# A change to a kernel

A Trainium2 kernel in Tile for eight cores. Each change is traced through the code before it is run; then its result is given, and at the end why.

## The inputs

From the reference program:

~~~python
D_MODEL = 1024
BATCH = 1
SEQ = 128
DEPTH = 2
DEC_BATCH = 1
DEC_SEQ = 1024
PAST_LEN = 256
GRID_W = 64
N_MIXERS = 2
N_GLA_LAYERS = (DEPTH + N_MIXERS - 1) // N_MIXERS
N_FNET_LAYERS = DEPTH // N_MIXERS
GLA_HEADS = 4
GLA_QK = D_MODEL // 2
GLA_V = D_MODEL
GLA_DK = GLA_QK // GLA_HEADS
GLA_DV = GLA_V // GLA_HEADS
GATE_RANK = 16
GATE_TAU = 16.0
CHUNK = 64
GLA_IN = 2 * GLA_QK + 2 * GLA_V + 2 * GATE_RANK
FNET_GROUPS = 4
FNET_GW = D_MODEL // FNET_GROUPS
FFN_DIM = 2816
CONV_W = 3
EPS = 1e-6
kernel_name = "hybrid_gla_fnet_diffusion_step"
_drawn_inputs = setup_float32
def setup_float32(seed: int = 0) -> dict:
    key = jax.random.key(0)
    ks = jax.random.split(key, 24)
    f32 = jnp.float32
    nrm = lambda k, shape, s: jax.random.normal(k, shape, f32) * s
    D = D_MODEL
    return {
        'x_prompt': nrm(ks[0], (BATCH, SEQ, D), 1.0),
        'x_sample': nrm(ks[1], (DEC_BATCH, DEC_SEQ, D), 1.0),
        'state_gla': nrm(ks[2], (DEC_BATCH, N_GLA_LAYERS, 2, GLA_HEADS, GLA_DK, GLA_DV), 0.5),
        'c': nrm(ks[3], (DEC_BATCH, D), 1.0),
        'c_ctx': nrm(ks[4], (D,), 1.0),
        'norm_mix_g': 1.0 + nrm(ks[5], (DEPTH, D), 0.02),
        'norm_ffn_g': 1.0 + nrm(ks[6], (DEPTH, D), 0.02),
        'w_mod': nrm(ks[7], (DEPTH, D, 6 * D), 0.5 * D ** -0.5),
        'b_mod': nrm(ks[8], (DEPTH, 6 * D), 0.02),
        'gla_w_in': nrm(ks[9], (N_GLA_LAYERS, D, GLA_IN), D ** -0.5),
        'gla_w_g2': nrm(ks[10], (N_GLA_LAYERS, 2, GATE_RANK, GLA_QK), GATE_RANK ** -0.5),
        'gla_b_g': nrm(ks[11], (N_GLA_LAYERS, 2, GLA_QK), 0.1),
        'gla_norm_g': 1.0 + nrm(ks[12], (N_GLA_LAYERS, GLA_DV), 0.02),
        'gla_w_o': nrm(ks[13], (N_GLA_LAYERS, GLA_V, D), GLA_V ** -0.5),
        'fnet_w_in': nrm(ks[14], (N_FNET_LAYERS, D, D), D ** -0.5),
        'fnet_w_o': nrm(ks[15], (N_FNET_LAYERS, D, D), D ** -0.5),
        'ffn_w_up': nrm(ks[16], (DEPTH, D, 2 * FFN_DIM), D ** -0.5),
        'ffn_conv_w': nrm(ks[17], (DEPTH, CONV_W, FFN_DIM), CONV_W ** -0.5),
        'ffn_conv_b': nrm(ks[18], (DEPTH, FFN_DIM), 0.02),
        'ffn_w_down': nrm(ks[19], (DEPTH, FFN_DIM, D), FFN_DIM ** -0.5),
        'final_norm_g': 1.0 + nrm(ks[20], (D,), 0.02),
    }
def setup_float32(seed=0):
    import zlib
    import numpy as np
    out = dict(_drawn_inputs(seed))
    spreads = {}
    factors = {'state_gla': 8.0,
     'norm_ffn_g': 7.225,
     'gla_norm_g': 8.0,
     'ffn_conv_b': 8.0,
     'final_norm_g': 2.946}
    for name, (base, spread) in spreads.items():
        noise = np.random.default_rng([zlib.crc32(name.encode()), seed]).standard_normal(out[name].shape)
        drawn = base * np.exp(spread * noise) if base else spread * noise
        out[name] = __import__('jax').numpy.asarray(drawn.astype(out[name].dtype))
    for name, factor in factors.items():
        out[name] = (out[name] * factor).astype(out[name].dtype)
    return out
def setup_inputs():
    return {k: jnp.asarray(v).astype(jnp.bfloat16) for k, v in setup_float32(0).items()}
~~~

## The kernel

This version passes the check below. Parts that the changes do not touch are left out, as marked.

~~~python
import numpy as np
import ml_dtypes
from concourse import bass, mybir
BF = mybir.dt.bfloat16
F32 = mybir.dt.float32
OP = mybir.AluOpType
AF = mybir.ActivationFunctionType
AX = mybir.AxisListType
ALL = [list(range(8))]
C8 = ("core_a", "core_b", "hbm")
T = 144
FB = [(0, 128), (128, 128), (256, 96)]
def input_shard_spec():
    return {
        "x_prompt": (None, C8, None),
        "x_sample": (None, C8, None),
        "state_gla": (None, None, None, ("core_a", "core_b"), None, "hbm"),
        "c": (None, C8),
        "c_ctx": (C8,),
        "w_mod": (None, C8, None),
        "ffn_conv_w": (None, None, C8),
        "ffn_conv_b": (None, C8),
        "ffn_w_down": (None, C8, None),
    }
# ... lines 25 to 31 left out
    sb = ((p[:, None] >= np.arange(16)[None, :]) & (p[:, None] < 16)).astype(np.float64)
# ... lines 33 to 51 left out
def kernel(tc, ins, outs):
    nc = tc.nc
    V, S, P, G = nc.vector, nc.scalar, nc.tensor, nc.gpsimd
    ET = mybir.EngineType
# ... lines 56 to 59 left out
    SYNC = mybir.DependencyInfo(mybir.DependencyClass.Sync, mybir.DependencyReason.DATA)
    with tc.sbuf_pool(name="sb", bufs=1) as sp, tc.psum_pool(name="ps", bufs=8) as pp, \
            tc.manual_schedule(engines={ET.PE, ET.Activation, ET.DVE, ET.SP}):
        def sb(shape, dt=BF, name=None, tag=None, bufs=1):
            return sp.tile(shape, dt, name=name, tag=tag or name, bufs=bufs)
        def ps(dt=F32):
            return pp.tile([128, 512 if dt == F32 else 1024], dt, name="ps", tag="ps")
        def ld(out, in_, eng=None, after=None):
            i = (eng or nc.sync).dma_start(out=out, in_=in_)
            if after is not None:
                tc.add_manual_dep(i.ins, after.ins.name, SYNC)
            return i
        chain = []
        st = {}
        def ldc(out, in_, n=3):
            i = ld(out, in_, after=chain[-n] if len(chain) >= n else None)
            chain.append(i)
            return i
        def coll(dst, src, pat, kind):
            with tc.collective(replica_groups=ALL, shared_outs=[dst], sems=1) as cc:
                (recv,) = cc.sems
                inc = cc.remote_dma_broadcast_einops(dst, src, remote_sem=recv, **{kind: pat})
                cc.wait_inc(recv, inc, acquire=[dst])
        def a2a(dst, src):
            coll(dst, src, "R p S f -> S p R f", "rearrange")
        def ag(dst, src):
            coll(dst, src, "R p f -> S p R f", "repeat")
        def warm(n):
            if n <= 0:
                return
            p = ps()
            for _ in range(n):
                P.matmul(p[:, 0:512], cst[:, 128:256], cst[:, 0:512], start=True, stop=True)
        def TT(o, a, b, op):
            return V.tensor_tensor(o, a, b, op)
        NLE = "natural_log_exp_and_others"
        SIL = "silu_and_others"
# ... lines 97 to 103 left out
        wm0 = sb([128, 6144], BF, "wm0")
        wqk = sb([128, 8, 1056], BF, "wqk")
        wv = sb([128, 8, 1024], BF, "wv")
        wr = sb([128, 8, 1024], BF, "wr")
        wo = sb([128, 8, 1024], BF, "wo")
        w2 = sb([33, 1024], BF, "w2", tag="A")
        s0 = sb([128, 2, 128], BF, "s0")
        epst = sb([128, 1], F32, "epst")
# ... lines 112 to 147 left out
        MOD = sb([128, 96, 2], F32, "MOD")
        BM = sb([128, 128], F32, "BM")
        BM2 = sb([128, 64], F32, "BM2")
        mp = sb([128, 96, 2], F32, "mp")
        mall = sb([128, 8, 112], F32, "mall")
        def mods_part(b0, b1, w, cs):
            p = ps()
            for b in range(b0, b1):
                P.matmul(p[:, (b - b0) * 2:(b - b0) * 2 + 2], w[:, (b % 48) * 128 - cs:(b % 48) * 128 + 128 - cs], sc[:], start=True, stop=True)
            return V.tensor_copy(mp[:, b0:b1, :].rearrange("p a b -> p (a b)"), p[:, 0:(b1 - b0) * 2])
        def mods_ag(b0, b1):
            n = (b1 - b0) * 2
            ag(mall[:, :, 0:n], mp[:, b0:b1, :].rearrange("p a b -> p (a b)"))
        def mods_sum(b0, b1):
            n = (b1 - b0) * 2
            mv = MOD[:, b0:b1, :].rearrange("p a b -> p (a b)")
            V.tensor_reduce(mv, mall[:, :, 0:n].rearrange("p r f -> p f r"), AX.X, OP.add)
            TT(MOD[:, b0:b1, :], MOD[:, b0:b1, :], BM[:, b0:b1].unsqueeze(2).to_broadcast([128, b1 - b0, 2]), OP.add)
        ev = mods_part(0, 16, wm0, 0)
        mods_ag(0, 16)
        pt = ps(BF)
        P.transpose(pt[:, 0:128], vrows[:], ident)
        V.tensor_copy(BM[:], pt[:, 0:128])
        ld(wqk[:, :, 512:768], wiv[:, :, 512:768], after=ev)
        ldc(wqk[:, :, 768:1024], wiv[:, :, 768:1024])
        for o in (0, 256, 512, 768):
            ldc(wv[:, :, o:o + 256], wiv[:, :, 1024 + o:1280 + o])
        for o in (0, 256):
            ldc(wqk[:, :, o:o + 256], wiv[:, :, o:o + 256])
        ldc(s0[:], ins["state_gla"][0, 0, :, 0].rearrange("z k d -> k z d"))
        for o in (0, 256, 512, 768):
            ldc(wr[:, :, o:o + 256], wiv[:, :, 2048 + o:2304 + o])
        ld(vrows2[0:8, :], ins["final_norm_g"][:].rearrange("(b q) -> b q", q=128))
        ld(vrows2[8:10, :], ins["gla_norm_g"][0].rearrange("(b q) -> b q", q=128))
        ld(cwr[0:6, :], ins["ffn_conv_w"][:, :, :].rearrange("l t n -> (l t) n"))
        ld(cwr[6:8, :], ins["ffn_conv_b"][:, :])
        ldc(wm0[:, 2048:3584], ins["w_mod"][0, :, 2048:3584])
        ldc(wm0[:, 3584:5120], ins["w_mod"][0, :, 3584:5120])
        xT = sb([128, 8, T], F32, "xT")
        sq = sb([128, 8, T], BF, "sq")
        rs0 = sb([128, 2], F32, "rs0")
        xg0 = sb([16, 1024], BF, "xg0", tag="xg")
        sqf = sq[:].rearrange("p k t -> p (k t)")
        S.activation(sqf[:, 0:1024], xl[:], AF.Square, accum_out=ssq[:, 0:1])
        V.scalar_tensor_tensor(xg0[:], xc[:], 1.0, xc[:], OP.mult, OP.mult, accum_out=ssq[0:16, 1:2])
        S.activation(rs0[:], ssq[:], AF.Ln, bias=epst[:], scale=1.0 / 1024)
        S.activation(rs0[:], rs0[:], AF.Exp, scale=-0.5)
        xnl = sb([128, 1024], BF, "xnl", tag="act", bufs=3)
        xnc = sb([16, 1024], BF, "xnc", tag="RS")
        V.tensor_scalar(xnl[:], xl[:], rs0[:, 0:1], None, OP.mult)
        V.tensor_scalar(xnc[:], xc[:], rs0[0:16, 1:2], None, OP.mult)
        pn0, pn1, pnc = ps(BF), ps(BF), ps(BF)
        for k in range(8):
# ... lines 201 to 208 left out
        def rstd_of(sqv, w, out, n=1024.0):
            p = ps()
            for k in range(8):
                P.matmul(p[:, 0:w], ones, sqv[:, k, :], start=(k == 0), stop=(k == 7))
            S.activation(out, p[:, 0:w], AF.Ln, bias=epst[:], scale=1.0 / n)
            S.activation(out, out, AF.Exp, scale=-0.5)
        def gain(l, j, goff):
            g = sb([128, 8, 2], F32, f"G{l}{j}")
            b0 = l * 48 + (j + 1) * 8
            V.scalar_tensor_tensor(g[:], MOD[:, b0:b0 + 8, :], 1.0, BM[:, goff:goff + 8].unsqueeze(2).to_broadcast([128, 8, 2]), OP.add, OP.mult)
            b1 = l * 48 + j * 8
            return g, MOD[:, b1:b1 + 8, :]
        mods_sum(0, 16)
        g, bb = gain(0, 0, 96)
        hT = sb([128, 8, T], BF, "h")
# ... lines 224 to 229 left out
        def proj(w, c0, rhs, nb, evict, group=2, wd=T):
            for b in range(0, nb, group):
                p = ps()
                for i in range(group):
                    for k in range(8):
                        P.matmul(p[:, i * wd:(i + 1) * wd], w[:, k, c0 + (b + i) * 128:c0 + (b + i + 1) * 128], rhs(k), start=(k == 0), stop=(k == 7))
                evict(b, p)
# ... lines 237 to 244 left out
        PP = sb([128, 2, 4 * T + 1], F32, "PP", tag="u")
# ... lines 246 to 261 left out
        KS = G1[:, 1152:2176].rearrange("p (a t) -> p a t", a=8)
        kst = G1[:, 2176:3200].rearrange("p (a t) -> p a t", a=8)
        El = G1[:, 4224:5248].rearrange("p (a t) -> p a t", a=8)
        KSC = G1[:, 5248:5376].rearrange("p (a t) -> p a t", a=8)
# ... lines 266 to 270 left out
        D1, D2, Dd, Dl = DD1[:, 0], DD1[:, 1], DD2[:, 0], DD2[:, 1]
# ... lines 272 to 274 left out
        EAB = sb([128, 4, 8, 128], BF, "EAB", tag="yrB")
        E1, E2, Ep, Em = EAB[:, 0], EAB[:, 1], EAB[:, 2], EAB[:, 3]
# ... lines 277 to 279 left out
        QS = sb([128, 8, 128], BF, "QS", tag="act", bufs=3)
        W3 = sb([128, 3072], BF, "W3", tag="wd")
        QD, KD, XL = (W3[:, i * 1024:(i + 1) * 1024].rearrange("p (a t) -> p a t", a=8) for i in range(3))
        QC = sb([128, 8, 16], BF, "QC")
        KDC = sb([128, 8, 16], BF, "KDC")
# ... lines 285 to 291 left out
        M_ = lambda o, a, b: TT(o, a, b, OP.mult)
        vt = sb([128, 1024], BF, "vt", tag="act", bufs=3)
        def vproj(b):
            p = ps()
            for i in range(2):
                for k in range(8):
                    P.matmul(p[:, i * T:(i + 1) * T], wv[:, k, (b + i) * 128:(b + i + 1) * 128], hT[:, k, :], start=(k == 0), stop=(k == 7))
            S.copy(f2(vT[:, b:2 + b, :]), p[:, 0:2 * T])
        def GD(z):
            zs, X, PS_, PI_ = zsl[z], (PIz if z == 0 else PSz)[z], PSz[z], PIz[z]
            GT = lambda o, a, b: G.tensor_tensor(o, a, b, OP.subtract)
            for i in range(2):
                GT(Dd[:, zs, 64 * i:64 * i + 64], X[:, :, 64 * i:64 * i + 64], bc(PI_[:, :, 64 * i + 31:64 * i + 32], 64))
            GT(Dl[:, zs, :], X[:, :, 0:128], bc(PI_[:, :, 63:64], 128))
            if z == 1:
                GT(D2[:, zs, :], X[:, :, 0:128], bc(PI_[:, :, 127:128], 128))
                GT(Dc2[:, zs, :], X[:, :, 128:144], bc(PI_[:, :, 143:144], 16))
            else:
                GT(D1[:, zs, :], X[:, :, 0:128], bc(PS_[:, :, 0:1], 128))
                GT(Dc1[:, zs, :], X[:, :, 128:144], bc(PS_[:, :, 128:129], 16))
# ... lines 312 to 342 left out
        pv = ps(BF)
# ... lines 344 to 387 left out
        RS = sb([128, 8, T], BF, "RS")
        proj(wr, 0, hk, 8, lambda b, p: rsb.append(p))
        S.activation(Ep, Dd, AF.Exp, scale=r16)
        S.activation(Em, Dd, AF.Exp, scale=-r16)
        ShL = [sb([128, 9, 128], F32, f"ShL{i}", tag=("xg", "u")[i]) for i in range(2)]
        ShC = sb([128, 2, 9, 128], F32, "ShC", tag="ysA")
# ... lines 394 to 400 left out
        V.tensor_copy(Sh[1][:, 8, :], s0[:, 1, :])
        S.copy(SsL[:, 0, 0:128], s0[:, 0, :])
        S.copy(SsL[:, 7, 128:256], s0[:, 1, :])
        def chain_step(ch, c, eng=V):
            src, dst, u = (c, c + 1, c) if ch % 2 == 0 else (8 - c, 7 - c, 7 - c)
            eng.scalar_tensor_tensor(Sh[ch][:, dst, :], Sh[ch][:, src, :], dcv[ch // 2][:, u, ch % 2:ch % 2 + 1], (UrL, UrC)[ch // 2][:, u, (ch % 2) * 128:(ch % 2) * 128 + 128], OP.mult, OP.add)
        for hs, sgn in ((slice(0, 64), -r16), (slice(64, 128), r16)):
            S.activation(El[:, :, hs], Dl[:, :, hs], AF.Exp, scale=sgn)
        c0 = 0
        for n in (3, 2, 2):
            for c in range(c0, c0 + n):
                for ch in range(2):
                    chain_step(ch, c)
            cp = V.tensor_copy if c0 == 5 else S.copy
            cp(SsL[:, c0 + 1:c0 + n + 1, 0:128], Sh[0][:, c0 + 1:c0 + n + 1, :])
            cp(SsL[:, 7 - c0 - n:7 - c0, 128:256], Sh[1][:, 8 - c0 - n:8 - c0, :])
            c0 += n
        a2a(Sall[:, 0], SsL)
        S.activation(E1[:, 0:4, :], D1[:, 0:4, :], AF.Exp, scale=r16)
        S.activation(E2[:, 4:8, :], D2[:, 4:8, :], AF.Exp, scale=-r16)
        z0, z1 = zsl
        M_(QD[:, z0, :], ql, Ep[:, z0, :])
        M_(QD[:, z1, :], ql, Em[:, z1, :])
        M_(KD[:, z0, :], kl, Em[:, z0, :])
        M_(KD[:, z1, :], kl, Ep[:, z1, :])
        M_(XL[:, z0, 0:64], kl[:, :, 0:64], El[:, z0, 0:64])
        M_(XL[:, z0, 64:128], ql[:, :, 64:128], El[:, z0, 64:128])
        M_(XL[:, z1, 0:64], ql[:, :, 0:64], El[:, z1, 0:64])
        M_(XL[:, z1, 64:128], kl[:, :, 64:128], El[:, z1, 64:128])
        mods_part(16, 40, wm0, 0)
        mods_ag(16, 40)
        a2a(UrC32, UsC32)
        def ctx_chain(c0, c1):
            for c in range(c0, c1):
                for ch in range(2, 4):
                    chain_step(ch, c)
            V.tensor_copy(SsC[:, c0:c1, 0:128], Sh[2][:, c0:c1, :])
            V.tensor_copy(SsC[:, 8 - c1:8 - c0, 128:256], Sh[3][:, 9 - c1:9 - c0, :])
        A = sb([128, 8, 128], BF, "A")
        Ac = sb([128, 8, 16], BF, "Ac")
        V.memset(Ac[:], 0.0)
        p1 = ps()
        for z in range(2):
            p = ps()
            for h in range(4):
                s = 4 * z + h
                P.matmul(p[:, h * 128:(h + 1) * 128], KD[:, s, :], QD[:, s, :], start=True, stop=True)
            for h in range(4):
                s = 4 * z + h
                P.matmul(p1[:, s * 64:(s + 1) * 64], XL[:, s, :], XL[:, s, 64:128] if z == 0 else XL[:, s, 0:64], start=True, stop=True)
            TT(A[:, 4 * z:4 * z + 4, :], p[:].rearrange("p (h t) -> p h t", h=4), mask[z].unsqueeze(1).to_broadcast([128, 4, 128]), OP.mult)
        p1v = p1[:].rearrange("p (s t) -> p s t", s=8)
        S.copy(A[0:64, 0:4, 64:128], p1v[0:64, 0:4])
        V.tensor_copy(A[64:128, 4:8, 0:64], p1v[64:128, 4:8])
        warm(5)
        S.preload_act_table_set(SIL)
        for i in range(4):
            S.activation(f2(RS[:, 2 * i:2 * i + 2, :]), rsb[i][:, 0:2 * T], AF.Silu)
        M_(QS[:, z0, :], ql, E1[:, z0, :])
        evq = M_(QS[:, z1, :], ql, E2[:, z1, :])
        def ctx_prep():
            M_(QC[:, z0, :], qc, Ec1[:, z0, :])
            M_(QC[:, z1, :], qc, Ec2[:, z1, :])
            M_(KDC[:, z0, :], kc, Ecd[:, z0, :])
            M_(KDC[:, z1, :], kc, Ecd[:, z1, :])
        def ctx_qk():
            p = ps()
            for s in range(8):
                P.matmul(p[0:16, s * 16:(s + 1) * 16], KDC[:, s, :], QC[:, s, :], start=True, stop=True)
            for z in range(2):
                TT(Ac[0:16, 4 * z:4 * z + 4, :], p[0:16, 64 * z:64 * z + 64].rearrange("p (h t) -> p h t", h=4), mask16[z][0:16].unsqueeze(1).to_broadcast([16, 4, 16]), OP.mult)
# ... lines 472 to 480 left out
        og = sb([128, 8, T], BF, "og")
        osq = W3[:, 0:1152].rearrange("p (a t) -> p a t", a=8)
        xg2 = sb([128, 8, T], F32, "xg2", tag="xg")
        HALF = ((0, 64), (64, 80), (64, 64), (128, 16), (64, 40), (104, 40))
        PARTS = (((0, 64, 0),), ((0, 64, 0), (64, 80, 1)), ((0, 64, 0),), ((0, 16, 1),), ((0, 40, 0),), ((0, 24, 0), (24, 40, 1)))
        orstd = sb([128, 4, T], F32, "orstd")
        def o_mm(gr):
            c0, w = HALF[gr]
            p = ps()
            vv, AA, qq, ss, cc = (vct, Ac, QC, SaC, 0) if gr == 3 else (vt, A, QS, SaL, c0)
            for blk in range(8):
                h = blk // 2
                o = p[:, blk * w:(blk + 1) * w]
                for z in range(2):
                    P.matmul(o, vv[:, blk * 128:(blk + 1) * 128], AA[:, 4 * z + h, cc:cc + w], start=(z == 0), stop=False)
                for z in range(2):
                    P.matmul(o, ss[:, blk, z * 128:(z + 1) * 128], qq[:, 4 * z + h, cc:cc + w], start=False, stop=(z == 1))
            pv = p[:, 0:8 * w].rearrange("p (b t) -> p b t", b=8)
            return pv
        osqc = []
        def osv(gr):
            c0, w = HALF[gr]
            if gr != 3:
                return osq[:, :, c0:c0 + w]
            if not osqc:
                osqc.append(sb([128, 8, 16], BF, "osqc", tag="Ecd"))
            return osqc[0][:]
        def o_sq(gr, pv):
            c0, w = HALF[gr]
            S.activation(osv(gr), pv, AF.Square)
        def o_norm(gr):
            c0, w = HALF[gr]
            p = ps()
            for h in range(4):
                for a in range(2):
                    P.matmul(p[:, h * w:(h + 1) * w], ones, osv(gr)[:, 2 * h + a, :], start=(a == 0), stop=(a == 1))
            rv = orstd[:, :, c0:c0 + w]
            S.activation(rv, p[:, 0:4 * w].rearrange("p (h t) -> p h t", h=4), AF.Ln, bias=epst[:], scale=1.0 / 256)
            S.activation(rv, rv, AF.Exp, scale=-0.5)
        def o_mul(gr, pv):
            c0, w = HALF[gr]
            ot = sb([128, 8, 80], F32, "ot", tag="tmp")
            for a in range(2):
                TT(ot[:, a:8:2, 0:w], pv[:, a:8:2, :], orstd[:, :, c0:c0 + w], OP.mult)
            TT(og[:, :, c0:c0 + w], ot[:, :, 0:w], RS[:, :, c0:c0 + w], OP.mult)
        def gadd(hf, d0, nd, pv, l, j):
            c0, w = HALF[hf]
            tmp = sb([128, 8, 80], F32, "tmp")
            gt = MOD[:, l * 48 + j * 8 + d0:l * 48 + j * 8 + d0 + nd, :]
            for a, b, g in PARTS[hf]:
                TT(tmp[:, 0:nd, a:b], pv[:, :, a:b], gt[:, :, g:g + 1].to_broadcast([128, nd, b - a]), OP.mult)
            xv = xT[:, d0:d0 + nd, c0:c0 + w]
            st["ev"] = TT(xv, tmp[:, 0:nd, 0:w], xv, OP.add)
            S.activation(sq[:, d0:d0 + nd, c0:c0 + w], xv, AF.Square)
        def proj_half(hf, w_, src, evict):
            c0, w = HALF[hf]
            nd = 8 if w <= 40 else 4
            for d0 in range(0, 8, nd):
                p = ps()
                for i in range(nd):
                    for k in range(8):
                        P.matmul(p[:, i * w:(i + 1) * w], w_[:, k, (d0 + i) * 128:(d0 + i + 1) * 128], src[:, k, c0:c0 + w] if src.shape[2] == T else src[:, k, :], start=(k == 0), stop=(k == 7))
                evict(d0, nd, p[:, 0:nd * w].rearrange("p (d t) -> p d t", d=nd))
        def norm_half(hf, gb, dst, w0=4, w1=0, mid=None):
            c0, w = HALF[hf]
            g, bb = gb
            xgv = xg2[:, :, c0:c0 + w]
            for a, b, q in PARTS[hf]:
                TT(xgv[:, :, a:b], xT[:, :, c0 + a:c0 + b], g[:, :, q:q + 1].to_broadcast([128, 8, b - a]), OP.mult)
            rs = sb([128, T], F32, "rstd", bufs=2)
            warm(w0)
            rstd_of(sq[:, :, c0:c0 + w], w, rs[:, 0:w])
            warm(w1)
            if mid:
                mid()
            TT(xgv, xgv, rs[:, 0:w].unsqueeze(1).to_broadcast([128, 8, w]), OP.mult)
            for a, b, q in PARTS[hf]:
                st["hC"] = TT(dst[:, :, a:b], xgv[:, :, a:b], bb[:, :, q:q + 1].to_broadcast([128, 8, b - a]), OP.add)
        def hhalf(hf):
            return sb([128, 8, HALF[hf][1]], BF, f"h{'AB'[hf]}", tag=("vct", "hB")[hf])
        def ffn_in(hf, gb, w0, w1):
            hh = hhalf(hf)
            norm_half(hf, gb, hh, w0, w1)
            w = HALF[hf][1]
            H = sb([128, 8, 8 * w], BF, f"H{'AB'[hf]}", tag=f"H{'AB'[hf]}")
            ag(H[:], f2(hh[:]))
            return H[:].rearrange("p r (k t) -> p r k t", k=8)
        def load_up(l, after=None):
            wu = sb([128, 8, 2, 352], BF, f"wu{l}", tag="wu")
            src = ins["ffn_w_up"][l].rearrange("(k p) n -> p k n", p=128)
            ld(wu[:, :, 0, :], src[:, :, bass.ds(pid * 352, 352)], after=after)
            ld(wu[:, :, 1, :], src[:, :, bass.ds(pid * 352 + 2816, 352)])
            return wu
        def load_down(l):
            wd = sb([128, 3, 1024], BF, f"wd{l}", tag="wd")
            ld(wd[:, 0:2, :], ins["ffn_w_down"][l, 0:256].rearrange("(b p) n -> p b n", p=128))
            ld(wd[0:96, 2, :], ins["ffn_w_down"][l, 256:352, :])
            return wd
        wu0 = load_up(0, evq)
# ... lines 580 to 585 left out
        hv = {g: hs[g].rearrange("p (k t) -> p k t", k=8) for g in hs}
        def ffn0_ag(g):
            ag(Hs[g].rearrange("p (r f) -> p r f", r=8), hs[g])
        pvA = o_mm(0)
        o_sq(0, pvA)
        S.preload_act_table_set(NLE)
        pvB = o_mm(2)
        o_norm(0)
        o_sq(2, pvB)
        warm(7)
        o_norm(2)
        wd0 = load_down(0)
        ld(wm0[:, 5120:6144], ins["w_mod"][0, :, 5120:6144])
        warm(1)
        S.activation(Ec1[:, 0:4, :], Dc1[:, 0:4, :], AF.Exp, scale=r16)
        S.activation(Ec2[:, 4:8, :], Dc2[:, 4:8, :], AF.Exp, scale=-r16)
        S.activation(Ecd[:, 0:4, :], Dc1[:, 0:4, :], AF.Exp, scale=-r16)
        S.activation(Ecd[:, 4:8, :], Dc2[:, 4:8, :], AF.Exp, scale=r16)
        o_mul(0, pvA)
        mods_sum(16, 40)
        gb0 = gain(0, 3, 112)
        ga = lambda g: lambda d0, nd, pv: gadd(g, d0, nd, pv, 0, 2)
        proj_half(0, wo, og, ga(0))
        norm_half(0, gb0, hv[0], 0, 4, lambda: o_mul(2, pvB))
        ffn0_ag(0)
        V.memset(Sh[2][:, 0, :], 0.0)
        V.memset(Sh[3][:, 8, :], 0.0)
        ctx_chain(0, 2)
        proj_half(2, wo, og, ga(2))
        norm_half(2, gb0, hv[2], 5, 2, lambda: ctx_chain(2, 4))
        ffn0_ag(2)
        ctx_chain(4, 8)
        ctx_prep()
        a2a(Sall[:, 1], SsC)
        S.copy(fin[:, 0:128], Sh[2][:, 8, :])
        S.copy(fin[:, 128:256], Sh[3][:, 0, :])
        gate = []
        epst2 = ssq[:, 0:1]
        def cwb(l, b):
            n = FB[b][1]
            return [BM2[0:n, 10 + b * 8 + l * 3 + t:11 + b * 8 + l * 3 + t] for t in range(3)] + [BM2[0:n, 16 + b * 8 + l:17 + b * 8 + l]]
        def up_mm(wu, b, w, rhs, out):
            o, n = FB[b]
            for k in range(8):
                P.matmul(out[0:n], wu[:, k, w, o:o + n], rhs(k), start=(k == 0), stop=(k == 7))
        def conv_lat(l, b, p):
            n = FB[b][1]
            w0, w1, w2_, cb_ = cwb(l, b)
            act = sb([128, 8, 64], F32, "act", tag="act", bufs=3)
            src = p[0:n, :].rearrange("p (r t) -> p r t", t=64)
            dst = act[0:n]
            S.activation(dst, src, AF.Identity, bias=cb_, scale=w1)
            V.scalar_tensor_tensor(dst[:, :, 1:64], src[:, :, 0:63], w0, dst[:, :, 1:64], OP.mult, OP.add)
            V.scalar_tensor_tensor(dst[:, :, 0:63], src[:, :, 1:64], w2_, dst[:, :, 0:63], OP.mult, OP.add)
            return act
        def fin_lat(b, act, pg, u):
            n = FB[b][1]
            sa = sb([128, 8, 64], BF, "sa", bufs=2)
            S.activation(sa[0:n], act[0:n], AF.Silu)
            TT(u[0:n, b, :, 0:64], sa[0:n], pg[0:n, :].rearrange("p (r t) -> p r t", t=64), OP.mult)
        def up_ctx(l, wu, H):
            bk = []
            cb = sb([128, 3, 130], F32, "cb", tag="act", bufs=3)
            actc = sb([128, 3, 128], F32, "actc", tag="act", bufs=3)
            V.memset(cb[:, :, 0:130:129], 0.0)
            for b in range(3):
                n = FB[b][1]
                w0, w1, w2_, cb_ = cwb(l, b)
                p = ps()
                for w in range(2):
                    up_mm(wu, b, w, lambda k: H[:, :, k, :], p[:, w * 128:(w + 1) * 128])
                bk.append(p)
                S.copy(cb[0:n, b, 1:129], p[0:n, 0:128])
                S.activation(actc[0:n, b], cb[0:n, b, 1:129], AF.Identity, bias=cb_, scale=w1)
            return bk, actc, cb
        def conv_ctx(l, actc, cb):
            for b in range(3):
                n = FB[b][1]
                w0, w1, w2_, cb_ = cwb(l, b)
                ac, c = actc[0:n, b], cb[0:n, b]
                V.scalar_tensor_tensor(ac, c[:, 0:128], w0, ac, OP.mult, OP.add)
                V.scalar_tensor_tensor(ac, c[:, 2:130], w2_, ac, OP.mult, OP.add)
        def fin_ctx(bk, actc, u):
            sac = sb([128, 3, 128], BF, "sac", tag="sa", bufs=2)
            S.activation(sac[:, 0:2], actc[:, 0:2], AF.Silu)
            S.activation(sac[0:96, 2], actc[0:96, 2], AF.Silu)
            for b in range(3):
                n = FB[b][1]
                TT(u[0:n, b, :, 64:80], sac[0:n, b].rearrange("p (r t) -> p r t", t=16), bk[b][0:n, 128:256].rearrange("p (r t) -> p r t", t=16), OP.mult)
        def down_d(wd, uv, d, dst, e):
            w = uv.shape[3]
            p = ps()
            for b, (o, n) in enumerate(FB):
                P.matmul(p[:, 0:8 * w], wd[0:n, b, d * 128:(d + 1) * 128], uv[0:n, b], start=(b == 0), stop=(b == 2))
            e(dst, p[:, 0:8 * w].rearrange("p (r t) -> p r t", t=w))
        def sum_pe(gr, yr, l):
            w = HALF[gr][1]
            p = ps()
            for r in range(8):
                P.matmul(p[:, 0:8 * w], ident, yr[:, r, :], start=(r == 0), stop=(r == 7))
            gadd(gr, 0, 8, p[:, 0:8 * w].rearrange("p (d t) -> p d t", d=8), l, 5)
        def sum_tree(yr, d0, l):
            t2 = sb([128, 2, 256], F32, "t2", tag="RS")
            TT(yr[:, 0:4], yr[:, 0:4], yr[:, 4:8], OP.add)
            TT(t2[:], yr[:, 0:2], yr[:, 2:4], OP.add)
            TT(t2[:, 0], t2[:, 0], t2[:, 1], OP.add)
            gadd(0, d0, 4, t2[:, 0].rearrange("p (d t) -> p d t", d=4), l, 5)
        def ffn(l, wu, wd, HA, HB, HC, hk):
            def h(n):
                if n in hk:
                    hk[n]()
            U = sb([128, 3456], BF, "u", tag="u")
            uA = U[:, 0:1536].rearrange("p (b r t) -> p b r t", b=3, r=8)
            uB = U[:, 1536:3456].rearrange("p (b r t) -> p b r t", b=3, r=8)
            ra, rb = (lambda k: HA[:, :, k, :]), (lambda k: HB[:, :, k, :])
            for b in range(3):
                pa = ps()
                up_mm(wu, b, 0, ra, pa)
                h(f"A{b}a")
                pg = ps()
                up_mm(wu, b, 1, ra, pg)
                fin_lat(b, conv_lat(l, b, pa), pg, uA)
                h(f"A{b}g")
            pa = ps()
            up_mm(wu, 0, 0, rb, pa)
            act = conv_lat(l, 0, pa)
            h("B0a")
            YSA = sb([128, 2, 8, 256], BF, "YSA", tag="ysA")
            YRA = sb([128, 2, 8, 256], BF, "YRA", tag="yrA")
            st["YRA"] = YRA
            for d in range(8):
                down_d(wd, uA, d, YSA[:, d // 4, :, (d % 4) * 64:(d % 4) * 64 + 64], S.copy if d % 2 else V.tensor_copy)
                if d % 4 == 3:
                    a2a(YRA[:, d // 4], YSA[:, d // 4])
                h(f"D{d}")
            pg = ps()
            up_mm(wu, 0, 1, rb, pg)
            fin_lat(0, act, pg, uB)
            h("B0g")
            for b in (1, 2):
                pa = ps()
                up_mm(wu, b, 0, rb, pa)
                h(f"B{b}a")
                pg = ps()
                up_mm(wu, b, 1, rb, pg)
                fin_lat(b, conv_lat(l, b, pa), pg, uB)
                h(f"B{b}g")
            bk, actc, cb = up_ctx(l, wu, HC)
            YSB = sb([128, 2, 8, 320], BF, "YSB", tag="ysB")
            YRB = sb([128, 2, 8, 320], BF, "YRB", tag="yrB")
            for g in range(2):
                for d in range(8):
                    down_d(wd, uB[:, :, :, 40 * g:40 * g + 40], d, YSB[:, g, :, d * 40:d * 40 + 40], V.tensor_copy if d % 4 == 3 else S.copy)
                    if g == 0 and d == 0:
                        conv_ctx(l, actc, cb)
                    if g == 0 and d == 1:
                        fin_ctx(bk, actc, uB)
                        S.preload_act_table_set(NLE)
                    if d == 7:
                        a2a(YRB[:, g], YSB[:, g])
                    h(f"{'EF'[g]}{d}")
            sum_pe(4, YRB[:, 0], l)
            r4 = hk["norm"](4)
            sum_pe(5, YRB[:, 1], l)
            r4()
            hk["norm"](5)()
        fw = sb([128, 8, 1024], BF, "fw", tag="wqk")
        tab = sb([128, 4, 2, 2, 2, 256], BF, "tab", tag="wv")
        wm1 = sb([128, 6144], BF, "wm1", tag="wr")
        fov = ins["fnet_w_o"][0].rearrange("(k p) n -> p k n", p=128)
        ur = []
        ub = {}
        def l_A1g():
            gate.append(S.copy(epst2, epst[:]))
            ld(wm1[:], ins["w_mod"][1], after=gate[0])
            ld(fw[:], ins["fnet_w_in"][0].rearrange("(k p) n -> p k n", p=128))
        def l_A2g():
            st["pvC"] = o_mm(3)
            S.preload_act_table_set(NLE)
            o_sq(3, st["pvC"])
        def l_B0a():
            o_norm(3)
            o_mul(3, st["pvC"])
        def l_D4():
            norm_half(3, gb0, hv[3], 0)
            ffn0_ag(3)
            S.preload_act_table_set(SIL)
            fo = sb([128, 8, 1024], BF, "fo", tag="wo")
            st["fo"] = fo
            ld(fo[:, :, 0:512], fov[:, :, 0:512])
            ld(fo[:, :, 512:1024], fov[:, :, 512:1024], after=st["hC"])
        def l_B1g():
            mods_part(40, 48, wm0, 0)
            mods_part(48, 96, wm1, 0)
            mods_ag(40, 96)
            fall = sb([128, 8, 256], BF, "fall", tag="yrB")
            ag(fall[:], fin[:])
            for z in range(2):
                for h in range(4):
                    ld(outs[2][0, 0, z, h].rearrange("k (a d) -> k a d", a=2), fall[:, 2 * h:2 * h + 2, z * 128:(z + 1) * 128])
            tv = tab[:].rearrange("p a b c d e -> p (a b c d e)")
            for i in range(2):
                ld(tv[:, 4096 * i:4096 * i + 4096], big_d[:, 4096 * i:4096 * i + 4096])
            ld(cst[:, 544:1824], small_d[:, 544:1824])
        def l_E1():
            mods_sum(40, 96)
            st["gb"] = gain(1, 0, 104)
            st["gb2"] = gain(1, 3, 120)
            sum_tree(st["YRA"][:, 0], 0, 0)
        def fnet_norm(g):
            if g == 0:
                hh = hhalf(0)
                ub[0] = sb([128, 8, 104], BF, "us0", tag="h")
                ur.append(sb([128, 8, T], BF, "ur", tag="og"))
            elif g == 4:
                st["h45"] = sb([128, 2, 8, 40], BF, "h45", tag="hB")
                hh = st["h45"][:, 0]
            else:
                hh = st["h45"][:, 1]
            norm_half(g, st["gb"], hh, 0, 0)
            def rest():
                if g == 5:
                    ub[5] = sb([128, 8, 40], BF, "us5", tag="orstd")
                u_ = ub[5][:] if g == 5 else ub[0][:, :, HALF[g][0]:HALF[g][0] + HALF[g][1]]
                proj_half(g, fw, hh, lambda d0, nd, pv: S.copy(u_[:, d0:d0 + nd, :], pv))
                if g == 4:
                    a2a(ur[0][:, :, 0:104], ub[0][:])
                if g == 5:
                    warm(7)
                    a2a(ur[0][:, :, 104:144], u_)
            return rest
        S.preload_act_table_set(SIL)
        ffn(0, wu0, wd0, Hk[0], Hk[2], Hk[3], {
            "A1a": ctx_qk, "A1g": l_A1g, "A2g": l_A2g, "B0a": l_B0a,
            "D1": lambda: proj_half(3, wo, og, ga(3)), "D4": l_D4, "B1g": l_B1g,
            "E1": l_E1, "E3": lambda: sum_tree(st["YRA"][:, 1], 4, 0),
            "F2": lambda: st.update(n0=fnet_norm(0)), "F5": lambda: st["n0"](), "norm": fnet_norm})
        ur, fo = ur[0], st["fo"]
        uc = sb([128, 128], BF, "uc", tag="QC")
        V.tensor_copy(uc[:].rearrange("p (r t) -> p r t", t=16), ur[:, :, 128:144])
        nid = sb([128, 128], BF, "nid", tag="Ec1")
        V.tensor_scalar(nid[:], ident, -1.0, None, OP.mult)
        uab = sb([128, 2, 512], BF, "uab", tag="A")
        uct = sb([128, 128], BF, "uct", tag="KDC")
        for sg, mt in enumerate((ident, nid[:])):
            p = ps()
            for r in range(4):
                P.matmul(p[:, r * 128:(r + 1) * 128], ur[:, r, 0:128], ident, start=True, stop=False)
                P.matmul(p[:, r * 128:(r + 1) * 128], ur[:, 4 + r, 0:128], mt, start=False, stop=True)
            (V.tensor_copy if sg else S.copy)(uab[:, sg, :], p[:])
        pt2 = ps(BF)
        P.transpose(pt2[:, 0:128], uc[:], ident)
# ... lines 838 to 841 left out
        VR1 = sb([128, 8, 2, 80], BF, "VR1", tag="yrB")
        f3 = lambda ap: ap.rearrange("p r a t -> p r (a t)")
        for hf, VS, VR in ((0, VS0, VR0), (1, VS1, VR1)):
            for cs_ in range(2):
                p = ps()
                for par in range(2):
                    for t in range(4):
                        P.matmul(p[:, par * 256:par * 256 + 256], uab[:, par, t * 128:(t + 1) * 128], tab[:, t, hf, par, cs_, :], start=(t == 0), stop=(t == 3))
                ev = (V.tensor_copy if cs_ else S.copy)(VS[:, :, cs_, 0:64].rearrange("p r (j a) -> p a r j", a=2), p[:].rearrange("p (a r j) -> p a r j", a=2, r=8))
            a2a(f3(VR[:]), f3(VS[:]))
            if hf == 0:
                S.copy(uct[:], pt2[:, 0:128])
                for cs_ in range(2):
                    p = ps()
                    P.matmul(p[:, 0:128], uct[:], (cxT, sxT)[cs_], start=True, stop=True)
                    V.tensor_copy(VS1[:, :, cs_, 64:80], p[:, 0:128].rearrange("p (r t) -> p r t", t=16))
        fT = sb([128, 8, T], BF, "fT", tag="RS")
        def chdft(hf, VR):
            c0, w = HALF[hf]
            for g0 in ((0,) if hf == 0 else (0, 2)):
                ng = 4 if hf == 0 else 2
                p = ps()
# ... lines 864 to 881 left out
        S.preload_act_table_set(SIL)
        def final(hf):
            c0, w = HALF[hf]
            if hf == 0:
                yT = hhalf(0)
            elif hf == 4:
                st["h45"] = sb([128, 2, 8, 40], BF, "y45", tag="hB")
                yT = st["h45"][:, 0]
            else:
                yT = st["h45"][:, 1]
            xgv = xg2[:, :, c0:c0 + w]
            TT(xgv, xT[:, :, c0:c0 + w], BM2[:, 0:8].unsqueeze(2).to_broadcast([128, 8, w]), OP.mult)
            rs = sb([128, T], F32, "rstd", bufs=2)
            rstd_of(sq[:, :, c0:c0 + w], w, rs[:, 0:w])
            TT(yT[:, :, :], xgv, rs[:, 0:w].unsqueeze(1).to_broadcast([128, 8, w]), OP.mult)
            yl = sb([64, 2, 512], BF, f"yl{hf}", tag={0: "og", 4: "RS", 5: "h"}[hf])
            ya = sb([w, 2, 8, 512], BF, f"ya{hf}", tag={0: "wv", 4: "wqk", 5: "wr"}[hf])
            def rest():
                for i in range(2):
                    pt = ps(BF)
                    for k in range(4):
                        P.transpose(pt[0:w, k * 128:(k + 1) * 128], yT[:, 4 * i + k, :], ident)
                    (V.tensor_copy if i else S.copy)(yl[0:w, i], pt[0:w, 0:512])
                with tc.collective(replica_groups=ALL, shared_outs=[ya[:, 0], ya[:, 1]], sems=2) as cc:
                    inc = [cc.remote_dma_broadcast_einops(ya[:, i], yl[0:w, i], remote_sem=cc.sems[i], repeat="R p f -> S p R f") for i in range(2)]
                    for i in range(2):
                        cc.wait_inc(cc.sems[i], inc[i], acquire=[ya[:, i]])
                nl = 24 if hf == 5 else w
                for i in range(2):
                    ov = outs[1][0].rearrange("(r p) d -> p r d", p=128)
                    ld(ov[c0:c0 + nl, :, 512 * i:512 * i + 512], ya[0:nl, i])
                    if hf == 5:
                        ld(outs[0][0].rearrange("(r p) d -> p r d", p=16)[:, :, 512 * i:512 * i + 512], ya[24:40, i])
            return rest
        def l1_B2a():
            S.preload_act_table_set(NLE)
            st["n0"] = final(0)
            S.preload_act_table_set(SIL)
        ffn(1, wu1, wd1, HA1, HB1[:, :, :, 0:64], HB1[:, :, :, 64:80], {
            "B0g": lambda: sum_tree(st["YRA"][:, 0], 0, 1), "B1a": lambda: sum_tree(st["YRA"][:, 1], 4, 1),
            "B2a": l1_B2a, "B2g": lambda: st["n0"](), "norm": final})
~~~

## The check

Each version is built for the chip and then run in the instruction-level simulator with its race detector on. The run must end, and the outputs must be finite and agree with the reference within bounds. A version can fail by a data race, a semaphore race, a deadlock, NaN or inf, wrong values, a read of memory that it has not written, or a refusal by the build. The simulator fills memory that was never written with NaN and refuses most reads of bytes that still belong to an earlier tile. Tile gives a tile its slot at its first write; tiles of one tag take their slots in the order in which the code first writes them, while other ready work may be reordered; a deadlock over slots is found when the kernel is built. The race detector takes semaphore waits and drains, with what follows from them, as order. Queue order serves between TensorE's matmuls and transposes, except in the row-tile case below; on another engine it does not order a compute instruction's write after an earlier compute instruction's read, whatever the distance. It also counts as data races, when nothing orders them, two engines on one PSUM bank and 32-partition quadrant, reads included; two matmuls from different row tiles of one tiling mode into one bank and quadrant; and two Pool instructions in which different Q7 cores both read or both write the same 16 partitions, the cores being counted from each operand's start partition. A wait on an engine's compute instruction covers its earlier compute instructions. Most reads of SBUF or PSUM bytes last written under another tensor's name are refused, padding included.

## Change 1, to the kernel above

~~~diff
--- before.py
+++ after.py
@@ -523,7 +523,7 @@
             for a in range(2):
                 TT(ot[:, a:8:2, 0:w], pv[:, a:8:2, :], orstd[:, :, c0:c0 + w], OP.mult)
             TT(og[:, :, c0:c0 + w], ot[:, :, 0:w], RS[:, :, c0:c0 + w], OP.mult)
-        def gadd(hf, d0, nd, pv, l, j):
+        def gadd(hf, d0, nd, pv, l, j, vsq=False):
             c0, w = HALF[hf]
             tmp = sb([128, 8, 80], F32, "tmp")
             gt = MOD[:, l * 48 + j * 8 + d0:l * 48 + j * 8 + d0 + nd, :]
@@ -531,7 +531,10 @@
                 TT(tmp[:, 0:nd, a:b], pv[:, :, a:b], gt[:, :, g:g + 1].to_broadcast([128, nd, b - a]), OP.mult)
             xv = xT[:, d0:d0 + nd, c0:c0 + w]
             st["ev"] = TT(xv, tmp[:, 0:nd, 0:w], xv, OP.add)
-            S.activation(sq[:, d0:d0 + nd, c0:c0 + w], xv, AF.Square)
+            if vsq:
+                TT(sq[:, d0:d0 + nd, c0:c0 + w], xv, xv, OP.mult)
+            else:
+                S.activation(sq[:, d0:d0 + nd, c0:c0 + w], xv, AF.Square)
         def proj_half(hf, w_, src, evict):
             c0, w = HALF[hf]
             nd = 8 if w <= 40 else 4
@@ -634,7 +637,7 @@
             act = sb([128, 8, 64], F32, "act", tag="act", bufs=3)
             src = p[0:n, :].rearrange("p (r t) -> p r t", t=64)
             dst = act[0:n]
-            S.activation(dst, src, AF.Identity, bias=cb_, scale=w1)
+            st["cv"] = S.activation(dst, src, AF.Identity, bias=cb_, scale=w1)
             V.scalar_tensor_tensor(dst[:, :, 1:64], src[:, :, 0:63], w0, dst[:, :, 1:64], OP.mult, OP.add)
             V.scalar_tensor_tensor(dst[:, :, 0:63], src[:, :, 1:64], w2_, dst[:, :, 0:63], OP.mult, OP.add)
             return act
@@ -689,7 +692,7 @@
             TT(yr[:, 0:4], yr[:, 0:4], yr[:, 4:8], OP.add)
             TT(t2[:], yr[:, 0:2], yr[:, 2:4], OP.add)
             TT(t2[:, 0], t2[:, 0], t2[:, 1], OP.add)
-            gadd(0, d0, 4, t2[:, 0].rearrange("p (d t) -> p d t", d=4), l, 5)
+            gadd(0, d0, 4, t2[:, 0].rearrange("p (d t) -> p d t", d=4), l, 5, True)
         def ffn(l, wu, wd, HA, HB, HC, hk):
             def h(n):
                 if n in hk:
@@ -731,6 +734,7 @@
                 fin_lat(b, conv_lat(l, b, pa), pg, uB)
                 h(f"B{b}g")
             bk, actc, cb = up_ctx(l, wu, HC)
+            h("C")
             YSB = sb([128, 2, 8, 320], BF, "YSB", tag="ysB")
             YRB = sb([128, 2, 8, 320], BF, "YRB", tag="yrB")
             for g in range(2):
@@ -750,19 +754,19 @@
             r4()
             hk["norm"](5)()
         fw = sb([128, 8, 1024], BF, "fw", tag="wqk")
-        tab = sb([128, 4, 2, 2, 2, 256], BF, "tab", tag="wv")
+        fo = sb([128, 8, 1024], BF, "fo", tag="wv")
         wm1 = sb([128, 6144], BF, "wm1", tag="wr")
         fov = ins["fnet_w_o"][0].rearrange("(k p) n -> p k n", p=128)
         ur = []
         ub = {}
-        def l_A1g():
-            gate.append(S.copy(epst2, epst[:]))
-            ld(wm1[:], ins["w_mod"][1], after=gate[0])
+        def l_A0g():
+            ld(wm1[:], ins["w_mod"][1], after=st["cv"])
             ld(fw[:], ins["fnet_w_in"][0].rearrange("(k p) n -> p k n", p=128))
+            ld(fo[:, :, 0:512], fov[:, :, 0:512])
         def l_A2g():
             st["pvC"] = o_mm(3)
+            o_sq(3, st["pvC"])
             S.preload_act_table_set(NLE)
-            o_sq(3, st["pvC"])
         def l_B0a():
             o_norm(3)
             o_mul(3, st["pvC"])
@@ -770,9 +774,6 @@
             norm_half(3, gb0, hv[3], 0)
             ffn0_ag(3)
             S.preload_act_table_set(SIL)
-            fo = sb([128, 8, 1024], BF, "fo", tag="wo")
-            st["fo"] = fo
-            ld(fo[:, :, 0:512], fov[:, :, 0:512])
             ld(fo[:, :, 512:1024], fov[:, :, 512:1024], after=st["hC"])
         def l_B1g():
             mods_part(40, 48, wm0, 0)
@@ -783,15 +784,16 @@
             for z in range(2):
                 for h in range(4):
                     ld(outs[2][0, 0, z, h].rearrange("k (a d) -> k a d", a=2), fall[:, 2 * h:2 * h + 2, z * 128:(z + 1) * 128])
+            tab = sb([128, 4, 2, 2, 2, 256], BF, "tab", tag="wo")
+            st["tab"] = tab
             tv = tab[:].rearrange("p a b c d e -> p (a b c d e)")
             for i in range(2):
                 ld(tv[:, 4096 * i:4096 * i + 4096], big_d[:, 4096 * i:4096 * i + 4096])
             ld(cst[:, 544:1824], small_d[:, 544:1824])
-        def l_E1():
+        def l_C():
             mods_sum(40, 96)
             st["gb"] = gain(1, 0, 104)
             st["gb2"] = gain(1, 3, 120)
-            sum_tree(st["YRA"][:, 0], 0, 0)
         def fnet_norm(g):
             if g == 0:
                 hh = hhalf(0)
@@ -816,11 +818,11 @@
             return rest
         S.preload_act_table_set(SIL)
         ffn(0, wu0, wd0, Hk[0], Hk[2], Hk[3], {
-            "A1a": ctx_qk, "A1g": l_A1g, "A2g": l_A2g, "B0a": l_B0a,
-            "D1": lambda: proj_half(3, wo, og, ga(3)), "D4": l_D4, "B1g": l_B1g,
-            "E1": l_E1, "E3": lambda: sum_tree(st["YRA"][:, 1], 4, 0),
-            "F2": lambda: st.update(n0=fnet_norm(0)), "F5": lambda: st["n0"](), "norm": fnet_norm})
-        ur, fo = ur[0], st["fo"]
+            "A1a": ctx_qk, "A0g": l_A0g, "A2g": l_A2g, "B0a": l_B0a,
+            "D2": lambda: proj_half(3, wo, og, ga(3)), "D5": l_D4,
+            "B1g": lambda: (l_B1g(), sum_tree(st["YRA"][:, 0], 0, 0)), "B2g": lambda: sum_tree(st["YRA"][:, 1], 4, 0), "C": l_C,
+            "E3": lambda: st.update(n0=fnet_norm(0)), "F0": lambda: st["n0"](), "norm": fnet_norm})
+        ur, tab = ur[0], st["tab"]
         uc = sb([128, 128], BF, "uc", tag="QC")
         V.tensor_copy(uc[:].rearrange("p (r t) -> p r t", t=16), ur[:, :, 128:144])
         nid = sb([128, 128], BF, "nid", tag="Ec1")
@@ -919,4 +921,4 @@
             S.preload_act_table_set(SIL)
         ffn(1, wu1, wd1, HA1, HB1[:, :, :, 0:64], HB1[:, :, :, 64:80], {
             "B0g": lambda: sum_tree(st["YRA"][:, 0], 0, 1), "B1a": lambda: sum_tree(st["YRA"][:, 1], 4, 1),
-            "B2a": l1_B2a, "B2g": lambda: st["n0"](), "norm": final})
+            "B2a": l1_B2a, "E1": lambda: st["n0"](), "norm": final})
~~~

### Trace

1. The hunks in order.
 - `gadd` gains `vsq`. When set, the square of `xv` goes to `sq` by a VectorE `TT` instead of ScalarE `Square`.
 - `conv_lat` stores its ScalarE Identity instruction in `st["cv"]`.
 - `sum_tree` passes `True`.
 - `ffn` calls a new hook "C" after `up_ctx`.
 - `fo` takes tag "wv" and is created early; `tab` moves to tag "wo" and is created in `l_B1g`.
 - `l_A1g` becomes `l_A0g`. The `gate` copy into `epst2` is gone, the `wm1` load waits on `st["cv"]`, and the first half of `fo` loads here.
 - `l_A2g` runs `o_sq` before the NLE preload.
 - `l_D4` loses the `fo` creation and its first half load.
 - `l_E1` becomes `l_C`, without `sum_tree`.
 - Hooks move: D1 to D2, D4 to D5, sum_tree to B1g and B2g, `fnet_norm(0)` from F2 to E3, its rest from F5 to F0. In layer 1, B2g moves to E1.

2. `sq` by VectorE. `TT(sq[:, d0:d0+nd, c0:c0+w], xv, xv, OP.mult)` reads fp32 SBUF twice in the same partitions and writes bf16 SBUF. Both inputs start in quadrant 0, so this is a legal `tensor_tensor`. It follows the write of `xv` on the same engine. The Trainium skill's VectorE page says the pipeline DRAIN does not make a same-engine read-after-write safe, but Tile tracks the RAW and emits the wait. `to_broadcast` is not involved. Closed.

3. Does the removed `gate` leave a reader of `epst2`? `epst2 = ssq[:, 0:1]` is written only by the gate copy; the printed lines read it nowhere else, since `rstd_of` and `o_norm` use `bias=epst[:]`. `gate[0]` was only the `after` of the `wm1` load. No printed use remains.

4. `st["cv"]` at hook A0g. In `ffn`, for b=0: `fin_lat(b, conv_lat(l, b, pa), pg, uA)` and then `h(f"A{b}g")`. `conv_lat` has run, so the key exists. The dependency goes from an ACT instruction already issued to a DMA on SP. The ACT instruction needs `pa` of A0, hence the gather of `Hk[0]`. No cycle: that gather was issued by `ffn0_ag(0)` earlier.

5. `fo` in "wv" at A0g. The earlier tile is `wv`, read by `vproj`, which precedes `ffn`; its calls are in omitted lines. In the code before, `tab` took "wv" at B1g. Could a reader of `wv` come after A0g? The printed hooks A1a (`ctx_qk`), A2g (`o_mm(3)`) read `KDC`, `QC`, `vct`, `Ac`, `SaC`; none reads `wv`. `vct` is filled from `vT` in front of `ffn`. So the slot's release precedes the `fo` load. Size: 8·1024 bf16 = 16 KiB, equal to `tab` at 4·2·2·2·256 = 8192 bf16, so no growth.

6. `tab` in "wo" at B1g. `wo` is read by `proj_half(0)`, `proj_half(2)` and, at D2, `proj_half(3, wo, og, ga(3))`. Hook order in `ffn` is A0..A2, B0a, D0..D7, B0g, B1a, B1g. D2 precedes B1g, so the last read of `wo` is traced before the first write of `tab`. Later "ya" tiles use "wv", "wqk", "wr": `ya0` in "wv" now follows `fo` instead of `tab`. Is `fo` read after `ya0`'s first write? `fo` is the output projection of layer 1's mixer (the lines near `chdft` are partly left out), which precedes the second `ffn`; `final(0)` runs within it at B2a and writes `ya` at E1. `ya0` at w=64 is 2·8·512·2 bytes = 16 KiB, fitting the slot. Are the names `fo` and `tab` bound at use? `fo` is a local of `kernel`; `l_D4` reads it as a closure without assigning it. `tab` is assigned inside `l_B1g` (local) and again in `kernel` through `ur, tab = ur[0], st["tab"]`, before `tab[:, t, hf, par, cs_, :]`. Legal Python.

7. Halves of `fo`: `[0:512]` loads at A0g, `[512:1024]` at D5 with `after=st["hC"]`. `norm_half(3)` sets `hC` just before. All columns are written.

8. `o_sq(3)` before the NLE preload. Square then runs under SIL. The ScalarE page says a function missing from the active set gives a wrong result without a fault. Does silu's set hold Square? `gadd` already runs `AF.Square` under SIL for `sum_pe` or D1: at A2g NLE is loaded, and SIL returns at the end of `l_D4`, then the old E1 `sum_tree` square ran under SIL in the passing version. So Square is served there. Closed.

9. NLE and SIL at D2, D5. NLE is loaded at A2g; between then and SIL at D5, ACT runs Identity (`conv_lat` of B0), Copy, Ln, Exp, Square. `fin_lat(0, act, pg, uB)` with Silu is after the D loop, when SIL is back. Same set order as before.

10. `fnet_norm(0)` at E3. It uses Ln and Exp; `S.preload_act_table_set(NLE)` occurs at E1 inside `ffn` (`g == 0 and d == 1`), before E3. The last Silu, `fin_ctx`, sits in that branch too. It needs `st["gb"]` (hook C, earlier) and `sq` of columns 0:64 for all k (both `sum_tree` calls, B1g and B2g, earlier). Good.

11. Does `l_C` precede all users of MOD it writes? `sum_tree` calls `gadd(0, d0, 4, ..., l=0, j=5)`, which reads `MOD[:, 0*48 + 5*8 + d0 : ...]`, that is columns 40 to 44 at B1g and 44 to 48 at B2g. Who writes MOD 40:48? `mods_sum(0,16)` writes 0:16, `mods_sum(16,40)` writes 16:40, `mods_sum(40,96)` writes 40:96. The last stands in `l_C`. In `ffn`, `h("C")` comes after `for b in (1, 2)`, hence after B1g and B2g. In the old code `l_E1` ran `mods_sum(40, 96)` first and `sum_tree` afterwards in the same hook.

12. Could another line fill MOD 40:48 first? `MOD = sb([128, 96, 2], F32, "MOD")` has no initialiser in the printed lines, and `mods_part(40, 48, wm0, 0)` writes `mp`, not MOD. `mods_ag(40, 96)` fills `mall`. Only `mods_sum` writes MOD. Tile derives RAW from the order in which the code writes: the read at B1g sees no earlier write of those bytes, and the later `mods_sum` becomes a WAR behind it. So `TT(tmp[:, 0:nd, a:b], pv[:, :, a:b], gt[...]...)` reads memory never written, on every schedule.

13. The remaining places. `t2` in tag "RS" at B1g: `RS` is last read by `o_mul(3)` at B0a, earlier. `fall` and `YRA` use "yrB" and "yrA", distinct. `YRB` takes "yrB" after `fall`'s output DMAs. `ub[0]` in "h" and `ur` in "og" at E3: `og`'s last reader is D2. `hhalf(0)` takes tag "vct", last read at A2g. The rest at F0 uses the result of E3. Layer 1 E1: `h("E1")` follows `fin_ctx`, and `st["n0"]` was set at B2a. Layer 1 `sum_tree` reads MOD 88:96, written by then.

14. Weighing. Slots, tables and the new VectorE square close. The reading of MOD 40:48 in `sum_tree` at B1g and again at B2g, before `mods_sum(40, 96)` at C, is certain on every schedule and is met before any output. The forecast is a read of never-written memory; the NaN fill would otherwise carry into `xT`.

Verdict before the run: it reads memory that it has not written, or goes out of bounds (chance of passing: 3 in 100).

### Result

The version read memory that it had not written, or went out of bounds.

~~~text
concourse.bass_interp.WorkerFailure: Worker process crashed during simulation: 2 (exit code 1), 3 (exit code 1), 4 (exit code 1), 5 (exit code 1), 6 (exit code 1), 7 (exit code 1), 8 (exit code 1)
Worker 2 raised RuntimeError: Attempt to read data for sbuf tensor MOD_151 (id: 25) accessed memory that's uninitialized
(The other workers' errors are in this exception's `raised`, and on stderr.)
~~~

## Trying a fix

Steps 11 and 12 found this fault: `MOD_151` in worker 2's message is the tile `MOD`, whose columns 40:48 `gadd` reads from `sum_tree` at B1g and B2g, before `mods_sum(40, 96)`. The repair puts that sum between `l_B1g()` and the first `sum_tree`, leaving the gains at C.

~~~diff
--- before.py
+++ after.py
@@ -792,5 +792,4 @@
             ld(cst[:, 544:1824], small_d[:, 544:1824])
         def l_C():
-            mods_sum(40, 96)
             st["gb"] = gain(1, 0, 104)
             st["gb2"] = gain(1, 3, 120)
@@ -821,5 +820,5 @@
             "A1a": ctx_qk, "A0g": l_A0g, "A2g": l_A2g, "B0a": l_B0a,
             "D2": lambda: proj_half(3, wo, og, ga(3)), "D5": l_D4,
-            "B1g": lambda: (l_B1g(), sum_tree(st["YRA"][:, 0], 0, 0)), "B2g": lambda: sum_tree(st["YRA"][:, 1], 4, 0), "C": l_C,
+            "B1g": lambda: (l_B1g(), mods_sum(40, 96), sum_tree(st["YRA"][:, 0], 0, 0)), "B2g": lambda: sum_tree(st["YRA"][:, 1], 4, 0), "C": l_C,
             "E3": lambda: st.update(n0=fnet_norm(0)), "F0": lambda: st["n0"](), "norm": fnet_norm})
         ur, tab = ur[0], st["tab"]
~~~

`mods_sum(40, 96)` now follows `mods_ag(40, 96)` and precedes both reads of `MOD` columns 40:48; the gains at C still find 48:96 written. VectorE now waits for the gather within B1g, but the gather needs only `mp`, copied earlier, so no cycle arises. No tile or PSUM bank is added. The remaining risk is a fault of the moved `fo`, `tab` or hooks in left-out lines, which the early stop could have hidden; it weighs little. Chance of passing: 85 in 100.

The patched version passed the check.

The pass confirms that the first `sum_tree` needed the sum ahead of it; the patched version was not run on a chip. The patch cures the fault. VectorE gives up the overlap of the gather with B2, and blocks 48:96, first needed at C, are summed early too. Running both `sum_tree` calls after `l_C` would also serve, but would take back their move. The forecast's "needs only `mp`" is false: the gather writes `mall`, which `mods_sum(16, 40)` must first have read.

## Why change 1 failed

The rule, from the check, is that a tile's bytes must be written before they are read, and Tile takes that order from the code: a writer traced later cannot serve an earlier read. Before the change, `l_E1` ran `mods_sum(40, 96)` ahead of its own `sum_tree`, and E3 came later. A chip would be harmed too (not run): by the code's order the gate would multiply whatever SBUF held.

The trace in hindsight. The forecast was right, and by the real cause. Steps 11 and 12 decided it, and the run of the patched version bears them out.

Step 8 is false: "`gadd` already runs `AF.Square` under SIL for `sum_pe` or D1" and "the old E1 `sum_tree` square ran under SIL". D1 lay between the NLE preload at A2g and SIL in `l_D4`; E1 and `sum_pe` follow the NLE preload at g=0, d=1. All three ran under NLE. What does show Square under SIL is `o_sq(0, pvA)`, ahead of `S.preload_act_table_set(NLE)`.

Step 3 holds for the name `epst2` only: the same bytes, `ssq[:, 0:1]`, are also written by the first `AF.Square` through `accum_out` and read by the `Ln` into `rs0`. Both stand ahead of the removed copy, so its removal is still harmless.

Step 14's "is met before any output" does not follow from the code either: at B1g `l_B1g` issues the DMAs to `outs[2]` ahead of `sum_tree`.

Step 5 rested on left-out lines for the calls of `vproj` and the filling of `vct`, and step 6 for the use of `fo`. The patched version keeps those slot moves and the early `o_sq(3)`, and its pass settles these doubts for the simulator.

To carry over. When a read is moved earlier in the code, or its writer later, work out the index range it reads and check that the writes ahead of it in the code together cover that range.
